# A change to a kernel

A Trainium2 kernel in Tile. Each change is traced through the code before it is run; then its result is given, and at the end why.

## The inputs

From the reference program:

~~~python
D_MODEL = 1024
BATCH = 1
SEQ = 256
DEPTH = 1
HEAD_DIM = 64
N_SWA_HEADS = 8
N_SWA_KV = 2
WINDOW = 128
BLOCK = 128
N_DSA_HEADS = 4
N_IDX_HEADS = 4
IDX_DIM = 64
TOPK_MAX = 256
N_MEM_HEADS = 4
MEM_LEN = 256
N_BRANCH = 3
D_FF = 4 * D_MODEL
ROPE_THETA = 10000.0
EPS = 1e-6
SWA_WIDTH = N_SWA_HEADS * HEAD_DIM
SWA_KV_WIDTH = N_SWA_KV * HEAD_DIM
DSA_WIDTH = N_DSA_HEADS * HEAD_DIM
MEM_WIDTH = N_MEM_HEADS * HEAD_DIM
IN_SPLITS = (SWA_WIDTH, SWA_KV_WIDTH, SWA_KV_WIDTH,
             DSA_WIDTH, HEAD_DIM, HEAD_DIM,
             N_IDX_HEADS * IDX_DIM, IDX_DIM, N_IDX_HEADS,
             MEM_WIDTH, N_BRANCH * D_MODEL)
D_IN = sum(IN_SPLITS)
DEPTH_2 = 2
N_A_LAYERS = DEPTH_2 // 2
N_B_LAYERS = DEPTH_2 - N_A_LAYERS
DN_ALPHA = (2.0 * DEPTH_2) ** 0.25
DN_BETA = (8.0 * DEPTH_2) ** -0.25
LN_EPS = 1e-5
FFN_DIM = int(math.ceil(8 * D_MODEL / 3 / 256)) * 256
SGU_HIDDEN = 4 * D_MODEL
SGU_HALF = SGU_HIDDEN // 2
SGU_GROUPS = 8
SGU_CHUNK = 128
N_HEADS = 16
def setup_inputs(seed=0):
    out = dict(first_inputs(seed))
    for name, value in second_inputs(seed + 1).items():
        if name != "x":
            out[name + "_2"] = value
    return out
def setup_inputs(seed=0):
    import zlib
    import numpy as np
    out = dict(_drawn_inputs(seed))
    spreads = {}
    factors = {'g_mix': 3.291,
     'b_gate': 8.0,
     'sinks': 23.624,
     'g_mem': 8.0,
     'g_mlp': 3.131,
     'g_final': 2.758,
     'rel_table_2': 4.062,
     'sgu_ln_g_2': 8.0,
     'sgu_ln_b_2': 51.02,
     'sgu_b_s_2': 4.737,
     'cmp_b1_2': 22.891}
    for name, (base, spread) in spreads.items():
        noise = np.random.default_rng([zlib.crc32(name.encode()), seed]).standard_normal(out[name].shape)
        drawn = base * np.exp(spread * noise) if base else spread * noise
        out[name] = jnp.asarray(drawn.astype(out[name].dtype))
    for name, factor in factors.items():
        out[name] = (out[name] * factor).astype(out[name].dtype)
    return out
~~~

## The kernel

This version passes the check below. Parts that the changes do not touch are left out, as marked.

~~~python
import math
from contextlib import ExitStack
import numpy as np
import concourse.bass as bass
import concourse.tile as tile
from concourse import mybir
import concourse._compat as _compat
def _quiet(msg, *args, **kwargs):
    pass
_compat.warn_once_per_call_stack = _quiet
_compat.log.warn_once_per_call_stack = _quiet
try:
    bass.log.warn_once_per_call_stack = _quiet
except Exception:
    pass
F32 = mybir.dt.float32
F32R = mybir.dt.float32r
I32 = mybir.dt.int32
AF = mybir.ActivationFunctionType
OP = mybir.AluOpType
AX = mybir.AxisListType
S = 256
D = 1024
KT = 8
EPS = 1e-6
LN_EPS = 1e-5
ALPHA = float(np.float32(4.0 ** 0.25))
BIG = 1e30
REPL = -3e38
class Null:
    def __getattr__(self, n):
        return self
    def __call__(self, *a, **k):
        return self
    def __getitem__(self, i):
        return self
    def __enter__(self):
        return self
    def __exit__(self, *a):
        return False
def flat(t):
    return t.rearrange("p a b -> p (a b)")
def consts():
# ... lines 44 to 53 left out
    hot = np.zeros((128, 384))
# ... lines 55 to 69 left out
class Stream:
    def __init__(self, nc, raw, hi, lo, specs, ahead_dma, ahead_prep):
        self.nc, self.raw, self.hi, self.lo = nc, raw, hi, lo
        self.dry = specs is None
        self.specs = [] if self.dry else specs
        self.i = self.nd = self.np = 0
        self.ad, self.ap = ahead_dma, ahead_prep
        self.r, self.t = {}, {}
    def load(self):
        ap, a, b = self.specs[self.nd]
        r = self.raw.tile([128, a, b], F32, name="wr")
        self.nc.sync.dma_start(r, ap)
        self.r[self.nd] = r
        self.nd += 1
    def prep(self):
# ... lines 85 to 87 left out
        for i in range(2):
            v = r[:, i * a // 2:(i + 1) * a // 2]
            h = self.hi.tile([128, a // 2, b], F32R, name="wh")
            l = self.lo.tile([128, a // 2, b], F32R, name="wl")
# ... lines 92 to 96 left out
    def pump(self):
        if self.dry:
            return
        n = len(self.specs)
        while self.nd < min(n, self.i + self.ad):
            self.load()
        while self.np < min(n, self.i + self.ap):
            self.prep()
    def get(self, w, r0, nk, c0, c1, pump=True):
        if self.dry:
            ap = w[r0:r0 + nk * 128, c0:c1].rearrange("(k p) n -> p k n", p=128)
            self.specs.append((ap, nk, c1 - c0))
            return [(Null(), Null()), (Null(), Null())]
        self.i += 1
        if pump or self.np < self.i:
            self.pump()
        return self.t.pop(self.i - 1)
class Ker:
    def __init__(self, tc, nc, I, C, ccols, out, specs):
        self.tc, self.nc, self.I, self.C, self.cc, self.out, self.specs = tc, nc, I, C, ccols, out, specs
        self.dry = specs is None
    def pool(self, name, bufs=1, **k):
        return Null() if self.dry else self.tc.tile_pool(name=name, bufs=bufs, **k)
    def run(self, stop=None):
        self.stop = stop
        with ExitStack() as es:
            P = lambda n, b=1, **k: es.enter_context(self.pool(n, b, **k))
# ... lines 124 to 133 left out
    def bank(self, tag="u"):
        return self.ps.tile([128, 512], F32, name=tag, tag=tag)
    def big(self, shape, dt=F32):
        return self.bp.tile(shape, dt, name="big", tag="big")
    def med(self, shape, dt=F32):
        return self.mp.tile(shape, dt, name="med", tag="med")
    def t2(self, shape, dt=F32):
        return self.tp.tile(shape, dt, name="t2", tag="t2")
    def small(self, n=1, name="s"):
        return self.sm.tile([128, n], F32, name=f"{name}{n}", tag=f"{name}{n}")
    def new_xT(self):
        return self.big([128, KT, S], F32R), self.big([128, KT, S], F32R)
    def load_cst(self, n, pool):
        a, b = self.cc[n]
        self.c[n] = pool.tile([128, b - a], F32, name="c_" + n)
        self.nc.scalar.dma_start(self.c[n], self.C[:, a:b])
    def cst(self, n):
        return self.c[n]
    def col(self, n, k):
        g, r = self.vec[n]
        return self.vt[g][:, r + k:r + k + 1]
    def dump(self, name, rows):
        if self.stop == name:
            for t in range(2):
                self.nc.sync.dma_start(self.out[0, t * 128:(t + 1) * 128], rows(t))
            return True
    def const(self):
# ... lines 161 to 164 left out
        self.ident = self.cst("ident")
        self.vec, self.vt = {}, []
        for g, names in enumerate((("ln_g_2", "ln_b_2", "g_mix", "g_mem", "g_mlp", "g_final"),
# ... lines 168 to 179 left out
            t = self.cp.tile([128, 128], F32, name=f"vt{g}")
            nc.vector.tensor_copy(t[:, :r], ps[:, :r])
            self.vt.append(t)
    def mm3(self, out, lh, ll, rh, rl, start, stop, **k):
        mm = self.nc.tensor.matmul
        mm(out, lh, rh, start=start, stop=False, **k)
        mm(out, lh, rl, start=False, stop=False, **k)
        mm(out, ll, rh, start=False, stop=stop, **k)
    def up(self, w, xh, xl, ps):
        for f in range(2):
            o = ps[:, f * S:(f + 1) * S]
            fs = slice(f * 128, (f + 1) * 128)
            for k in range(KT):
                wh, wl = w[k // 4]
                self.mm3(o, wh[:, k % 4, fs], wl[:, k % 4, fs], xh[:, k], xl[:, k], k == 0, k == KT - 1)
    def row(self, ws, xh, xl, out, t):
        ts = slice(t * 128, (t + 1) * 128)
        k = 0
        nk = KT // len(ws)
        for wh, wl in ws:
            for i in range(nk):
                self.mm3(out, xh[:, k, ts], xl[:, k, ts], wh[:, i], wl[:, i], k == 0, k == KT - 1)
                k += 1
    def down(self, w, hh, hl, acc, t, first, last):
        ts = slice(t * 128, (t + 1) * 128)
        mm = self.nc.tensor.matmul
        for k, (wh, wl) in enumerate(w):
            st, en = first and k == 0, last and k == 1
            for a, b, s, e in ((hh, wh, st, False), (hh, wl, False, False), (hl, wh, False, en)):
                for n in range(2):
                    mm(acc[t][n], a[:, k, ts], b[:, 0, n * 512:(n + 1) * 512], start=s, stop=e)
    def down_last(self, ws, hs, acc, t):
        ts = slice(t * 128, (t + 1) * 128)
        for n, c0, c1 in ((0, 0, 512), (1, 0, 256), (1, 256, 512)):
            for i, (w, (hh, hl)) in enumerate(zip(ws, hs)):
                for k, (wh, wl) in enumerate(w):
                    ns = slice(n * 512 + c0, n * 512 + c1)
                    self.mm3(acc[t][n][:, c0:c1], hh[:, k, ts], hl[:, k, ts], wh[:, 0, ns], wl[:, 0, ns], False,
                             i == 1 and k == 1, skip_group_check=c0 > 0)
    def split(self, h, l, x):
        self.nc.scalar.copy(h, x)
        self.nc.vector.tensor_sub(l, x, h.bitcast(F32))
    def rsqrt(self, nh):
        nc = self.nc
        y, a = self.small(name="nwy"), self.small(name="nwa")
        nc.vector.tensor_scalar(y.bitcast(I32), nh.bitcast(I32), -0.5, 519526879.0, op0=OP.mult, op1=OP.add)
        for _ in range(3):
            nc.vector.tensor_scalar(a, y, y, nh, op0=OP.mult, op1=OP.mult)
            nc.vector.tensor_scalar(y, a, 1.5, y, op0=OP.add, op1=OP.mult)
        return y
    def rms_rows(self, x, n, part=None):
        nc = self.nc
        mv, nh = self.stats(x, D, part), self.small(name="nh")
        nc.vector.tensor_scalar(nh, mv[:, 0:1], mv[:, 0:1], mv[:, 1:2], op0=OP.mult, op1=OP.add)
        nc.vector.tensor_scalar(nh, nh, -0.5, -0.5 * EPS, op0=OP.mult, op1=OP.add)
        y = self.rsqrt(nh)
        for h in range(2):
            hs = slice(h * 512, (h + 1) * 512)
            nc.vector.tensor_scalar(n[:, hs], x[:, hs], y, None, op0=OP.mult)
    def stats(self, x, width, part=None):
        nc = self.nc
        cuts = [0, 512, 768, 1024] if width == D else list(range(0, width + 1, 512))
        m = len(cuts) - 1
        st, mv = self.small(m * 6, "bst"), self.small(2, "bmv")
        for i, (c0, c1) in enumerate(zip(cuts, cuts[1:])):
            if part:
                part(c0, c1)
            nc.vector.bn_stats(st[:, 6 * i:6 * i + 6], x[:, c0:c1])
        nc.vector.bn_aggr(mv, st)
        return mv
    def ln_rows(self, x, width, part=None):
        nc = self.nc
        mv, nh = self.stats(x, width, part), self.small(name="nh")
        nc.vector.tensor_scalar(nh, mv[:, 1:2], -0.5, -0.5 * LN_EPS, op0=OP.mult, op1=OP.add)
        y = self.rsqrt(nh)
        for c in range(0, width, 512):
            nc.vector.tensor_scalar(x[:, c:c + 512], x[:, c:c + 512], mv[:, 0:1], y, op0=OP.subtract, op1=OP.mult)
# ... lines 257 to 259 left out
        ts = slice(t * 128, (t + 1) * 128)
# ... lines 261 to 296 left out
    def accs(self):
        return [[self.bank("acc") for _ in range(2)] for _ in range(2)]
    def ff(self, x, ups, act, wd, acc, hooks={}):
        nc, W = self.nc, self.W
# ... lines 301 to 303 left out
        c1 = 256 * m
        def dn(c, pump=True):
            return W.get(wd, c * 256, 2, 0, D, pump)
        nk = KT // m
        ws = [W.get(ups[0], 0, nk, 0, c1)]
# ... lines 309 to 352 left out
        ws = [dn(n - 2), dn(n - 1)]
# ... lines 354 to 357 left out
    def relu2(self, p, _, rows):
        nc = self.nc
        r = self.t2([128, 512], F32)
        y = self.t2([128, 512], F32)
        nc.scalar.activation(r, p, AF.Relu)
        nc.vector.tensor_mul(y, r, r)
        return y
    def swiglu(self, p, p3, rows):
        nc = self.nc
        n = 256 if rows else 512
        r = self.t2([128, 512], F32)
        y = self.t2([128, 512], F32)
        nc.scalar.activation(r[:, :n], p, AF.Silu)
        nc.vector.tensor_mul(y[:, :n], p3, r[:, :n])
        return y[:, :n]
    def hl(self):
        return (self.t2([128, 2, S], F32R), self.t2([128, 2, S], F32R))
    def rope_tables(self, p):
        nc, I = self.nc, self.I
        pos = p.tile([128, 2], I32, name="pos")
        nc.scalar.dma_start(pos, I["positions"].rearrange("o (t p) -> p (o t)", p=128))
        posf = p.tile([128, 2], F32, name="posf")
        nc.vector.tensor_copy(posf, pos)
        r = p.tile([128, 2, 32], F32, name="ang")
        q = p.tile([128, 2, 32], F32, name="angq")
# ... lines 383 to 394 left out
        cosT = p.tile([128, 2, 64], F32, name="cosT")
        sinT = p.tile([128, 2, 64], F32, name="sinT")
# ... lines 397 to 402 left out
        return cosT, sinT
    def rope(self, P, c0, nh, out, tmp, o0=0, paired=False):
        nc = self.nc
        n = nh * 64
        for t in range(2):
# ... lines 408 to 422 left out
            nc.vector.tensor_add(out[:, t, o0:o0 + n], out[:, t, o0:o0 + n], tmp[:, t, o0:o0 + n])
    def pair_T(self, src, dst, scale=1.0):
        ps = self.bank()
        for t in range(2):
            self.nc.tensor.transpose(ps[:, t * 128:(t + 1) * 128], src(t), self.ident)
        self.nc.scalar.activation(dst, ps[:, :S], AF.Copy, scale=scale)
    def rms_T(self, x, t, g, xT):
        n = self.med([128, D])
        self.rms_rows(x, n)
        self.norm_T(n, t, lambda k: self.col(g, k), None, xT)
    def heads(self, H, nk, score, mask, init, nm, den, vop):
        nc = self.nc
        nb = nk // 128
        G = min(H, 8 // nb)
        po = self.bank("acc")
        for h0 in range(0, H, G):
            PT = self.med([128, 8, 128])
            for h in range(h0, h0 + G):
# ... lines 441 to 447 left out
                else:
                    src = self.t2([128, 256], F32)[:, :nk]
                    nc.vector.tensor_tensor_reduce(src, ps[:, :nk], mask(h), 1.0, init(h), op0=OP.add, op1=OP.min,
                                                   accum_out=m)
                nc.scalar.activation(e[:, :nk], src, AF.Exp, bias=m, scale=-1.0, accum_out=den[:, h:h + 1])
                for b in range(nb):
                    i = (h - h0) * nb + b
                    if i % 4 == 0:
                        pt = self.bank("acc")
                    nc.tensor.transpose(pt[:, (i % 4) * 128:(i % 4 + 1) * 128], e[:, b * 128:(b + 1) * 128],
                                        self.ident)
                    if i % 4 == 3:
                        dst = flat(PT[:, i - 3:i + 1])
                        if (i // 4) % 2:
                            nc.vector.tensor_copy(dst, pt)
                        else:
                            nc.scalar.copy(dst, pt)
            for h in range(h0, h0 + G):
                for b in range(nb):
                    nc.tensor.matmul(po[:, h * 64:(h + 1) * 64], PT[:, (h - h0) * nb + b], vop(h, b),
                                     start=b == 0, stop=b == nb - 1)
        return po
    def attention(self, units, score_bank, pts):
        nc = self.nc
        groups = []
        for u in units:
            nb = u[0] // 128
            if groups and groups[-1][0][0] == u[0] and len(groups[-1]) * nb < 4:
                groups[-1].append(u)
            else:
                groups.append([u])
        es, PTs = {}, {}
        def front(i):
            e = es[i] = self.t2([128, 512])
            for j, (nk, score, mask, init, nm, den, v, out, done) in enumerate(groups[i]):
                ps = score_bank()
                score(ps[:, :nk])
                ej = e[:, j * nk:(j + 1) * nk]
                if mask is None:
                    nc.vector.tensor_reduce(nm, ps[:, :nk], axis=AX.X, op=OP.min)
                    src = ps[:, :nk]
                else:
                    nc.vector.tensor_tensor_reduce(ej, ps[:, :nk], mask, 1.0, init, op0=OP.add, op1=OP.min,
                                                   accum_out=nm)
                    src = ej
                nc.scalar.activation(ej, src, AF.Exp, bias=nm, scale=-1.0, accum_out=den)
        def middle(i):
            e, pt = es.pop(i), pts[i % 2]
            n = len(groups[i]) * groups[i][0][0]
            for c in range(0, n, 128):
                nc.tensor.transpose(pt[:, c:c + 128], e[:, c:c + 128], self.ident)
            PT = PTs[i] = self.t2([128, 512])
            if i % 3 == 0:
                nc.vector.tensor_copy(PT[:, :n], pt[:, :n])
            else:
                nc.scalar.copy(PT[:, :n], pt[:, :n])
        def back(i):
            PT = PTs.pop(i)
            c = 0
            for nk, score, mask, init, nm, den, v, out, done in groups[i]:
                nb = nk // 128
                for b in range(nb):
                    nc.tensor.matmul(out, PT[:, c:c + 128], v(b), start=b == 0, stop=b == nb - 1)
                    c += 128
                if done:
                    done()
        n = len(groups)
        for i in range(n + 3):
            if i < n:
                front(i)
            if 0 <= i - 2 < n:
                middle(i - 2)
            if 0 <= i - 3 < n:
                back(i - 3)
    def scale_heads(self, out, po, f, H):
        v = lambda a: a.rearrange("p (h d) -> p h d", d=64)
        self.nc.vector.tensor_mul(v(out), v(po), f[:, :, None].to_broadcast([128, H, 64]))
    def rows_T(self, rows, t, nt, oh, ol, step=1, tag="acc"):
        nc = self.nc
        ts = slice(t * 128, (t + 1) * 128)
        for j0 in range(0, nt, 4):
            m = min(4, nt - j0)
            ps = self.bank(tag)
            for j in range(m):
                nc.tensor.transpose(ps[:, j * 128:(j + 1) * 128], rows[:, (j0 + j) * 128:(j0 + j + 1) * 128], self.ident)
            v = ps.rearrange("p (j s) -> p j s", s=128)[:, :m, ::step]
            o = oh[:, j0:j0 + m, ts]
            nc.scalar.copy(o, v)
            nc.vector.tensor_sub(ol[:, j0:j0 + m, ts], v, o.bitcast(F32))
    def proj_out(self, wd, h, acc, hooks={}):
        W = self.W
        n = wd.shape[0] // 256
        dn = lambda c: W.get(wd, c * 256, 2, 0, D)
        hs = h(0)
        for c in range(n - 2):
            w = dn(c)
            nxt = h(c + 1)
            for t in range(2):
                self.down(w, *hs, acc, t, c == 0, False)
            hs = nxt
        hs = [hs, h(n - 1)]
        ws = [dn(n - 2), dn(n - 1)]
        for t in range(2):
            yield
            self.down_last(ws, hs, acc, t)
        yield
# ... lines 554 to 567 left out
    def rms_bound(self, R, acc, g, name, last):
        nc = self.nc
        X = self.big([128, 2, D])
# ... lines 571 to 573 left out
        def A(t):
            def part(c0, c1):
                nc.vector.tensor_add(X[:, t, c0:c1], acc[t][c0 // 512][:, c0 % 512:(c1 - 1) % 512 + 1], R[:, t, c0:c1])
            n[t] = self.med([128, D])
            self.rms_rows(X[:, t], n[t], part)
        def B(t):
            self.norm_T(n[t], t, lambda k: self.col(g, k), None, xT)
        def C(t):
            if last:
                nc.vector.scalar_tensor_tensor(X[:, t], n[t], ALPHA, gB, op0=OP.mult, op1=OP.mult)
        return A, B, C, X, xT
    def bcast(self, row, name):
        t = self.gp.tile([128, row.shape[1]], F32, name=name)
        self.nc.scalar.dma_start(t, row.to_broadcast([128, row.shape[1]]))
        return t
    def ln_bound(self, R, acc, layer, i, scale, last=False):
# ... lines 590 to 593 left out
        X = None if last else self.big([128, 2, D])
# ... lines 595 to 598 left out
        def A(t):
            r[t] = self.med([128, D])
            def part(c0, c1):
                nc.vector.scalar_tensor_tensor(r[t][:, c0:c1], acc[t][c0 // 512][:, c0 % 512:(c1 - 1) % 512 + 1], scale,
                                               R[:, t, c0:c1], op0=OP.mult, op1=OP.add)
            self.ln_rows(r[t], D, part)
        def B(t):
            if last:
                nc.vector.tensor_mul(r[t], r[t], gB)
                nc.vector.tensor_add(r[t], r[t], bB)
                nc.sync.dma_start(self.out[0, t * 128:(t + 1) * 128], r[t])
                return
            self.norm_T(r[t], t, lambda k: self.col("ln_g_2", o + k), lambda k: self.col("ln_b_2", o + k), xT)
        def C(t):
            if last:
                return
            nc.vector.scalar_tensor_tensor(X[:, t], r[t], ALPHA, gB, op0=OP.mult, op1=OP.mult)
            nc.vector.tensor_add(X[:, t], X[:, t], bB)
        return A, B, C, X, xT
    def ffn(self, x, layer, i, acc, hooks={}):
        I = self.I
        return self.ff(x, [I["ffn_w1_2"][layer, i], I["ffn_w3_2"][layer, i]], self.swiglu, I["ffn_w2_2"][layer, i],
                       acc, hooks)
    def chain(self, R, mgh, mgl):
        I = self.I
        acc = self.accs()
        s = self.proj_out(I["w_out"][0], lambda c: (mgh[:, 2 * c:2 * c + 2], mgl[:, 2 * c:2 * c + 2]), acc)
        next(s)
        def step(s, bound, make):
            A, B, C, X, x = bound
            acc = self.accs() if make else None
            nxt = make(x, acc) if make else None
            self.weave(s, A, B, C, nxt)
            return nxt, X, x, acc
        s, X, x, acc = step(s, self.rms_bound(R, acc, "g_mlp", "x1", False), lambda x, acc: self.ff(
            x, [I["w_mlp_in"][0]], self.relu2, I["w_mlp_out"][0], acc))
        if self.dump("x1", lambda t: X[:, t]):
            return
        s, X, x, acc = step(s, self.rms_bound(X, acc, "g_final", "b1", True), lambda x, acc: self.ffn(x, 0, 0, acc))
        if self.dump("ab1", lambda t: X[:, t]):
            return
        s, X, x, acc = step(s, self.ln_bound(X, acc, 0, 0, 0.5), lambda x, acc: self.sgu(x, acc))
        if self.dump("ah0", lambda t: X[:, t]):
            return
        s, X, x, acc = step(s, self.ln_bound(X, acc, 0, 1, 1.0), lambda x, acc: self.ffn(x, 0, 1, acc))
        if self.dump("ah1", lambda t: X[:, t]):
            return
        s, X, x, acc = step(s, self.ln_bound(X, acc, 0, 2, 0.5), lambda x, acc: self.kv_ffn(x, acc))
        if self.dump("ah2", lambda t: X[:, t]):
            return
        s, X, x, acc = step(s, self.ln_bound(X, acc, 1, 0, 0.5), lambda x, acc: self.nsa(x, acc))
        if self.dump("ah3", lambda t: X[:, t]):
            return
        s, X, x, acc = step(s, self.ln_bound(X, acc, 1, 1, 1.0), lambda x, acc: self.ffn(x, 1, 1, acc))
# ... lines 653 to 655 left out
    def sgu(self, x, acc):
        nc, I, W = self.nc, self.I, self.W
        w_in = I["sgu_w_in_2"][0]
        H = 2048
        wT = self.med([128, 8, 128])
        ws = self.med([128, 8, 128])
# ... lines 662 to 671 left out
        def vrow(ws, j, t):
            ps = self.bank()
            self.row(ws, *x, ps, t)
            nc.scalar.activation(v[t][:, j * 512:(j + 1) * 512], ps, AF.Gelu)
        def vw(j):
            c = H + j * 512
            return W.get(w_in, 0, 4, c, c + 512) + W.get(w_in, 512, 4, c, c + 512)
        ws = W.get(w_in, 0, 4, H, H + 512)
        yield
        ws = ws + W.get(w_in, 512, 4, H, H + 512, False)
# ... lines 682 to 703 left out
        def mixed(c):
            ps = self.bank()
            for f in range(2):
                for t in range(2):
                    o = f * S + t * 128
                    nc.tensor.matmul(ps[:, o:o + 128], v[t][:, (2 * c + f) * 128:(2 * c + f + 1) * 128], wT[:, c],
                                     start=True, stop=True)
            y = self.t2([128, 512], F32)
            nc.vector.tensor_add(y.rearrange("p (n t) -> p n t", n=4), ps.rearrange("p (n t) -> p n t", n=4),
                                 bs[:, c:c + 1].to_broadcast([128, 4, 128]))
            nc.vector.tensor_mul(y, y, flat(u[c // 4][:, 2 * (c % 4):2 * (c % 4) + 2]))
            h, l = self.hl()
            self.split(flat(h), flat(l), y)
            return h, l
        yield from self.proj_out(I["sgu_w_out_2"][0], mixed, acc)
    def toeplitz(self):
        nc, I = self.nc, self.I
        rel = self.p2.tile([32, 16], F32, name="rel")
        nc.scalar.dma_start(rel, I["rel_table_2"])
        self.load_cst("hot", self.p2)
        ps = self.bank()
        nc.tensor.matmul(ps[:16, :384], rel, self.cst("hot")[:32], start=True, stop=True)
        f = self.med([16, 384])
        nc.vector.memset(f[:, 256:], BIG)
        nc.vector.tensor_scalar(f[:, :256], ps[:16, :256], -1.0, None, op0=OP.mult)
        scr = self.dp.tile([16, 384], F32, name="scr")
        nc.scalar.dma_start(scr, f)
        out = []
        for i in range(2):
            tp = self.big([128, 8, 256])
            if not self.dry:
                src = bass.AP(tensor=scr.tensor, offset=scr.offset + i * 8 * 384, ap=[[1, 128], [384, 8], [1, 256]])
                nc.scalar.dma_start(tp, src)
            out.append(tp)
        return out
    def kv_ffn(self, x, acc):
        nc, I, W = self.nc, self.I, self.W
# ... lines 741 to 743 left out
        kvs = [kvc, self.kv[:, 0], self.kv[:, 1]]
        def row(ws, j, t):
            ps = self.bank()
            self.row(ws, *x, ps, t)
            nc.scalar.copy(kvs[j][:, t], ps)
        def ld(j):
            return W.get(kvw, 0, 4, j * 512, (j + 1) * 512) + W.get(kvw, 512, 4, j * 512, (j + 1) * 512)
        ws = W.get(kvw, 0, 4, 0, 512)
        yield
        ws = ws + W.get(kvw, 512, 4, 0, 512, False)
# ... lines 754 to 761 left out
        self.kT = self.big([128, 2, 4, S])
        def heads_T(slot, put):
            d = self.med([128, 2, 4, 2, 64])
            for t in range(2):
                src = kvs[slot // 2][:, t, slot % 2 * 256:(slot % 2 + 1) * 256].rearrange("p (g d) -> p g d", g=4)
                nc.vector.tensor_copy(d[:, t], src[:, :, None, :].to_broadcast([128, 4, 2, 64]))
            for a in range(2):
                ps = self.bank()
                for g in range(2):
                    for t in range(2):
                        nc.tensor.transpose(ps[:, g * S + t * 128:g * S + (t + 1) * 128],
                                            d[:, t, 2 * a + g].rearrange("p a b -> p (a b)"), self.ident)
                put(a, ps.rearrange("p (g s) -> p g s", g=2))
        for slot in (2, 4):
            heads_T(slot, lambda a, ps: nc.scalar.copy(self.kT[:, slot // 2 - 1, 2 * a:2 * a + 2], ps))
        pe = self.p2.tile([128, 2, 16], F32, name="pe")
        per = self.med([32, 128])
        nc.scalar.dma_start(per, I["cmp_pe_2"].rearrange("s (j a) d -> (s j) (a d)", a=2))
        ps = self.bank()
        nc.tensor.transpose(ps[:, :32], per, self.ident[:32, :32])
        nc.vector.tensor_copy(flat(pe), ps[:, :32])
        self.w2 = self.p2.tile([128, 2, 2, 64], F32, name="w2")
        self.w2d = self.p2.tile([128, 2, 2, 64], F32, name="w2d")
# ... lines 785 to 789 left out
        for slot in range(2):
            T = self.med([128, 4, S])
            def put(a, ps):
                gs = slice(2 * a, 2 * a + 2)
                nc.scalar.copy(T[:64, gs], ps[:64])
                nc.vector.tensor_copy(T[64:, gs, :S - 1], ps[64:, :, 1:])
# ... lines 796 to 805 left out
        def compress():
            hid = []
            for s in range(2):
                w1 = I["cmp_w1_2"][s]
                ws = W.get(w1, 0, 8, 0, 256) + W.get(w1, 1024, 8, 0, 256)
                ps = self.bank()
                fh, fo = fl[0][:, s], fl[1][:, s]
                for f in range(2):
                    k = 0
                    for wh, wl in ws:
                        for i in range(4):
                            fs = slice(f * 128, (f + 1) * 128)
                            self.mm3(ps[:, f * 60:(f + 1) * 60], wh[:, i, fs], wl[:, i, fs], fh[:, k], fo[:, k],
                                     k == 0, k == 15)
                            k += 1
                h = self.p2.tile([128, 2, 60], F32, name=f"hid{s}")
                for f in range(2):
                    nc.scalar.activation(h[:, f], ps[:, f * 60:(f + 1) * 60], AF.Gelu, bias=self.col("cmp_b1_2", 2 * s + f))
                hid.append(h)
            self.kcT = self.p2.tile([128, 60], F32, name="kcT")
            ps = self.bank()
            for f in range(2):
                nc.tensor.matmul(ps[:, :60], self.w2d[:, f].rearrange("p a b -> p (a b)"), hid[0][:, f],
                                 start=f == 0, stop=f == 1)
            nc.vector.tensor_copy(self.kcT, ps[:, :60])
            hr = self.med([128, 2, 4, 4, 32])
            nc.vector.memset(hr, 0.0)
            for f in range(2):
                for r in range(4):
                    nc.vector.tensor_copy(hr[:, f, :, r, :15], hid[1][:, f].rearrange("p (g n) -> p g n", g=4))
            self.vc = self.p2.tile([128, 4, 4, 64], F32, name="vc")
            nc.vector.memset(self.vc, 0.0)
            ps = self.bank()
            for g in range(4):
                for f in range(2):
                    nc.tensor.matmul(ps[:, g * 64:(g + 1) * 64], hr[:, f, g].rearrange("p a b -> p (a b)"),
                                     self.w2[:, 1, f], start=f == 0, stop=f == 1)
            for r in range(4):
                rs = slice(32 * r, 32 * r + 32)
                nc.vector.tensor_copy(self.vc[rs, :, r], ps[rs, :256].rearrange("p (g d) -> p g d", g=4))
        f = self.ffn(x, 1, 0, acc, {2: compress})
        for _ in range(3):
            next(f)
        yield from f
    def nsa(self, x, acc):
        nc, I, W = self.nc, self.I, self.W
        wq = I["nsa_w_qg_2"][0]
        qT = self.big([128, KT, S])
        tp = self.toeplitz()
        ws = W.get(wq, 0, 4, 0, 512)
        yield
        ws = ws + W.get(wq, 512, 4, 0, 512, False)
        rows = []
        for t in range(2):
            ps = self.bank()
            self.row(ws, *x, ps, t)
            r = self.t2([128, 512], F32)
            nc.scalar.copy(r, ps)
            rows.append(r)
            yield
        W.pump()
        def put(f, ps):
            nc.scalar.activation(flat(qT[:, f:f + 2]).rearrange("p (a s) -> p a s", s=128),
                                 ps.rearrange("p (a s) -> p a s", s=128)[:, :, ::-1], AF.Copy, scale=-0.125)
        for c in range(2, 4):
            ws = W.get(wq, 0, KT, c * 256, (c + 1) * 256)
            ps = self.bank()
            self.up(ws, *x, ps)
            put(2 * c, ps)
        for c in range(2):
            ps = self.bank()
            for f in range(2):
                for t in range(2):
                    o = f * S + t * 128
                    nc.tensor.transpose(ps[:, o:o + 128], rows[t][:, (2 * c + f) * 128:(2 * c + f + 1) * 128], self.ident)
            put(2 * c, ps)
        ws = W.get(wq, 0, KT, 1024, 1072)
        gn = self.p2.tile([128, 2, 48], F32, name="gn")
        ga = self.p2.tile([128, 2, 48], F32, name="ga")
        for t in range(2):
            ps = self.bank()
            self.row(ws, *x, ps[:, :48], t)
            nc.scalar.activation(gn[:, t], ps[:, :48], AF.Exp, scale=-1.0)
            ps = self.bank()
            nc.tensor.matmul(ps[:, :48], self.cst("anti"), gn[:, t], start=True, stop=True)
            nc.vector.tensor_copy(ga[:, t], ps[:, :48])
        nc.vector.tensor_scalar(ga, ga, 1.0, None, op0=OP.add)
        nc.vector.reciprocal(ga, ga)
        oh, ol = self.big([128, KT, S], F32R), self.big([128, KT, S], F32R)
        hb = lambda h: slice(64 * (h % 2), 64 * (h % 2) + 64)
        ec = self.p2.tile([128, 16, 32], F32, name="ec")
        nc.vector.memset(ec, 0.0)
        for t in range(2):
            ts = slice(t * 128, (t + 1) * 128)
            nk = (t + 1) * 128
            nn = 15 if t else 7
            c0 = 31 if t else 159
            gt = ga[:, t].rearrange("p (h b) -> p h b", b=3)
            orow = self.med([128, D])
            sc = self.t2([128, 16, 15], F32)
            for e in range(2):
                ps = self.bank()
                for j in range(8):
                    nc.tensor.matmul(ps[:, j * 16:j * 16 + nn], qT[64 * e:64 * e + 64, j, ts],
                                     self.kcT[64 * e:64 * e + 64, (j // 2) * 15:(j // 2) * 15 + nn], start=True, stop=True)
                v = ps[:, :128].rearrange("p (h n) -> p h n", n=16)
                for i in range(2):
                    nc.vector.tensor_add(sc[:, 8 * i + e:8 * i + e + 7:2, :nn], v[:, 4 * i:4 * i + 4, :nn],
                                         tp[i][:, e::2, c0:c0 + 16 * (nn - 1) + 1:16])
            nm, den = self.small(16, "nmc"), self.small(16, "denc")
            nc.vector.tensor_reduce(nm, sc[:, :, :nn], axis=AX.X, op=OP.min)
            nc.vector.tensor_sub(sc[:, :, :nn], sc[:, :, :nn], nm[:, :, None].to_broadcast([128, 16, nn]))
            nc.scalar.activation(ec[:, :, :nn], sc[:, :, :nn], AF.Exp, scale=-1.0)
            nc.vector.tensor_reduce(den, ec[:, :, :nn], axis=AX.X, op=OP.add)
            nc.vector.reciprocal(den, den)
            if t == 0:
                nc.vector.tensor_scalar(den, den, self.cst("rowok"), None, op0=OP.mult)
            nc.vector.tensor_mul(den, den, gt[:, :, 0])
            pt = self.bank()
            for g in range(4):
                nc.tensor.transpose(pt[:, g * 128:(g + 1) * 128], ec[:, 4 * g:4 * g + 4].rearrange("p a b -> p (a b)"), self.ident)
            pc = self.t2([128, 4, 128], F32)
            nc.vector.tensor_copy(flat(pc), pt)
            for i in range(2):
                po = self.bank()
                for g in range(2):
                    nc.tensor.matmul(po[:, g * S:(g + 1) * S], pc[:, 2 * i + g],
                                     self.vc[:, 2 * i + g].rearrange("p a b -> p (a b)"), start=True, stop=True)
                self.scale_heads(orow[:, i * 512:(i + 1) * 512], po, den[:, 8 * i:8 * i + 8], 8)
            units = []
            for b in range(2):
                for i in range(2):
                    nm, den = self.small(8, "nm"), self.small(8, "den")
                    po = acc[i][0]
                    def done(b=b, i=i, den=den, po=po):
                        rc = self.small(8, "rc")
                        nc.vector.reciprocal(rc, den)
                        nc.vector.tensor_mul(rc, rc, gt[:, 8 * i:8 * i + 8, 1 + b])
                        tmp = self.t2([128, 512], F32)
                        self.scale_heads(tmp, po, rc, 8)
                        os_ = orow[:, i * 512:(i + 1) * 512]
                        nc.vector.tensor_add(os_, os_, tmp)
                    for h in range(8):
                        hh = 8 * i + h
                        units.append((
                            nk, lambda o, hh=hh, b=b: nc.tensor.matmul(
                                o, qT[hb(hh), hh // 2, ts], self.kT[hb(hh), b, hh // 4, :nk], start=True, stop=True),
                            tp[i][:, h, 256 - nk:], BIG, nm[:, h:h + 1], den[:, h:h + 1],
                            lambda kb, hh=hh, b=b: self.kv[:, b, kb, 256 + (hh // 4) * 64:320 + (hh // 4) * 64],
                            po[:, h * 64:(h + 1) * 64], done if h == 7 else None))
            self.attention(units, self.bank, (acc[0][1], acc[1][1]))
            self.rows_T(orow, t, KT, oh, ol, -1, "u")
        yield from self.proj_out(I["nsa_w_o_2"][0], lambda c: (oh[:, 2 * c:2 * c + 2], ol[:, 2 * c:2 * c + 2]), acc)
    def mixers(self, p):
        nc, I, W = self.nc, self.I, self.W
        w_in, wm = I["w_in"][0], I["w_mem_kv"][0]
        R = self.big([128, 2, D])
# ... lines 963 to 968 left out
        sink = p.tile([128, 8], F32, name="sink")
        nc.scalar.dma_start(sink, I["sinks"].to_broadcast([128, 8]))
        nsink = p.tile([128, 8], F32, name="nsink")
        nc.vector.tensor_scalar(nsink, sink, -1.0, None, op0=OP.mult)
        x = self.new_xT()
        for t in range(2):
            self.rms_T(R[:, t], t, "g_mix", x)
        self.cosT, self.sinT = self.rope_tables(p)
        def rowproj(w, c0, c1, x, P):
            if c1 - c0 > 256:
                ws = W.get(w, 0, 4, c0, c1) + W.get(w, 512, 4, c0, c1)
            else:
                ws = W.get(w, 0, KT, c0, c1)
            for t in range(2):
                ps = self.bank()
                self.row(ws, *x, ps[:, :c1 - c0], t)
                if t:
                    nc.scalar.copy(P[:, t], ps[:, :c1 - c0])
                else:
                    nc.vector.tensor_copy(P[:, t], ps[:, :c1 - c0])
# ... lines 989 to 1004 left out
        PI = self.med([128, 2, 452])
# ... lines 1006 to 1008 left out
        vd = p.tile([128, 2, 64], F32, name="vd")
        nc.vector.tensor_copy(vd, PI[:, :, 64:128])
        qiT = p.tile([128, 2, S], F32, name="qiT")
        kiT = p.tile([128, S], F32, name="kiT")
        for j in range(2):
            self.pair_T(lambda t: Ri[:, t, j * 128:(j + 1) * 128], qiT[:, j])
        dup = p.tile([128, 2, 2, 64], F32, name="kidup")
        nc.vector.tensor_copy(dup, Ri[:, :, None, 256:320].to_broadcast([128, 2, 2, 64]))
        self.pair_T(lambda t: flat(dup[:, t]), kiT)
        wi = p.tile([128, 2, 4], F32, name="wi")
        nc.vector.tensor_scalar(wi, PI[:, :, 448:452], 1.0 / 16, None, op0=OP.mult)
        isc = p.tile([128, 384], F32, name="isc")
        madd = p.tile([128, 384], F32, name="madd")
        TK = [(0, 0, 128), (1, 128, 256)]
        for t, o, nk in TK:
# ... lines 1024 to 1043 left out
        kd = p.tile([128, 2, 64], F32, name="kd")
        self.rope(PI, 0, 1, kd, self.med([128, 2, 64]))
        dup2 = p.tile([128, 2, 2, 64], F32, name="kddup")
        nc.vector.tensor_copy(dup2, kd[:, :, None, :].to_broadcast([128, 2, 2, 64]))
        kdT = p.tile([128, S], F32, name="kdT")
        self.pair_T(lambda t: flat(dup2[:, t]), kdT)
        PM = self.med([128, 2, 512])
# ... lines 1051 to 1053 left out
        ksT = p.tile([128, S], F32, name="ksT")
        self.pair_T(lambda t: Rk[:, t], ksT)
        vs = p.tile([128, 2, 128], F32, name="vs")
# ... lines 1057 to 1059 left out
        qdT = p.tile([128, 2, S], F32, name="qdT")
        for j in range(2):
            self.pair_T(lambda t: Rd[:, t, j * 128:(j + 1) * 128], qdT[:, j], -0.125)
        PQ = self.med([128, 2, 512])
# ... lines 1064 to 1072 left out
        mkT = p.tile([128, 2, S], F32, name="mkT")
        qmT = p.tile([128, 2, S], F32, name="qmT")
        mv = p.tile([128, 2, S], F32, name="mv")
        w = W.get(wm, 0, KT, 0, 256)
        ps = self.bank()
# ... lines 1078 to 1081 left out
        ps = self.bank()
        self.up(w, *x, ps)
        nc.scalar.activation(flat(qmT), ps, AF.Copy, scale=-0.125)
# ... lines 1085 to 1092 left out
                def score(h, out):
                    q, k = qk(h, t)
                    nc.tensor.matmul(out, q, k[:, :nk], start=True, stop=True)
# ... lines 1096 to 1151 left out
_INS = ['x', 'mem', 'positions', 'g_mix', 'w_in', 'b_gate', 'sinks', 'g_mem', 'w_mem_kv', 'w_proj_swa', 'w_proj_dsa',
# ... lines 1153 to 1155 left out
def program(nc, arrays, stop=None):
    aps = {}
    for name, a in arrays.items():
        aps[name] = nc.dram_tensor(f"in_{name}_dram", a.shape, mybir.dt.from_np(a.dtype), kind="ExternalInput").ap()
    out = nc.dram_tensor("out_0_dram", (1, S, D), F32, kind="ExternalOutput").ap()
    _, cols = consts()
    C = aps.pop("consts")
    specs = Ker(Null(), Null(), aps, C, cols, out, None).run(stop)
    with tile.TileContext(nc) as tc:
        Ker(tc, nc, aps, C, cols, out, specs).run(stop)
def kernel(**inputs):
    import concourse.bacc as bacc
    from concourse.bass_utils import run_bass_kernel_spmd
    arrays = {n: np.ascontiguousarray(inputs[n]) for n in _INS}
    arrays["consts"] = consts()[0]
    nc = bacc.Bacc("TRN2", target_bir_lowering=False, num_devices=1)
    program(nc, arrays)
    r = run_bass_kernel_spmd(nc, [{f"in_{n}_dram": a for n, a in arrays.items()}], core_ids=[0])
    return r.results[0]["out_0_dram"]
~~~

## The check

Each version is built for the chip and then run in the instruction-level simulator with its race detector on. The run must end, and the outputs must be finite and agree with the reference within bounds. A version can fail by a data race, a semaphore race, a deadlock, NaN or inf, wrong values, a read of memory that it has not written, or a refusal by the build. The simulator fills memory that was never written with NaN and refuses most reads of bytes that still belong to an earlier tile. Tile gives a tile its slot at its first write; tiles of one tag take their slots in the order in which the code first writes them, while other ready work may be reordered; a deadlock over slots is found when the kernel is built.

## Change 1, to the kernel above

~~~diff
--- before.py
+++ after.py
@@ -467,7 +467,7 @@
                     nc.tensor.matmul(po[:, h * 64:(h + 1) * 64], PT[:, (h - h0) * nb + b], vop(h, b),
                                      start=b == 0, stop=b == nb - 1)
         return po
-    def attention(self, units, score_bank, pts):
+    def attention(self, units, score_bank, pts, side=iter(())):
         nc = self.nc
         groups = []
         for u in units:
@@ -519,6 +519,9 @@
                 middle(i - 2)
             if 0 <= i - 3 < n:
                 back(i - 3)
+            next(side, None)
+        for _ in side:
+            pass
     def scale_heads(self, out, po, f, H):
         v = lambda a: a.rearrange("p (h d) -> p h d", d=64)
         self.nc.vector.tensor_mul(v(out), v(po), f[:, :, None].to_broadcast([128, H, 64]))
@@ -720,9 +723,10 @@
         nc, I = self.nc, self.I
         rel = self.p2.tile([32, 16], F32, name="rel")
         nc.scalar.dma_start(rel, I["rel_table_2"])
-        self.load_cst("hot", self.p2)
+        hot = self.med([128, 384])
+        nc.scalar.dma_start(hot, self.C[:, self.cc["hot"][0]:self.cc["hot"][1]])
         ps = self.bank()
-        nc.tensor.matmul(ps[:16, :384], rel, self.cst("hot")[:32], start=True, stop=True)
+        nc.tensor.matmul(ps[:16, :384], rel, hot[:32], start=True, stop=True)
         f = self.med([16, 384])
         nc.vector.memset(f[:, 256:], BIG)
         nc.vector.tensor_scalar(f[:, :256], ps[:16, :256], -1.0, None, op0=OP.mult)
@@ -822,12 +826,15 @@
                 for f in range(2):
                     nc.scalar.activation(h[:, f], ps[:, f * 60:(f + 1) * 60], AF.Gelu, bias=self.col("cmp_b1_2", 2 * s + f))
                 hid.append(h)
-            self.kcT = self.p2.tile([128, 60], F32, name="kcT")
+            self.kcB = self.p2.tile([128, 4, 2, 16], F32, name="kcB")
+            nc.vector.memset(self.kcB, 0.0)
             ps = self.bank()
             for f in range(2):
                 nc.tensor.matmul(ps[:, :60], self.w2d[:, f].rearrange("p a b -> p (a b)"), hid[0][:, f],
                                  start=f == 0, stop=f == 1)
-            nc.vector.tensor_copy(self.kcT, ps[:, :60])
+            for e in range(2):
+                hs = slice(64 * e, 64 * e + 64)
+                nc.vector.tensor_copy(self.kcB[hs, :, e, :15], ps[hs, :60].rearrange("p (g n) -> p g n", g=4))
             hr = self.med([128, 2, 4, 4, 32])
             nc.vector.memset(hr, 0.0)
             for f in range(2):
@@ -867,11 +874,17 @@
         def put(f, ps):
             nc.scalar.activation(flat(qT[:, f:f + 2]).rearrange("p (a s) -> p a s", s=128),
                                  ps.rearrange("p (a s) -> p a s", s=128)[:, :, ::-1], AF.Copy, scale=-0.125)
-        for c in range(2, 4):
-            ws = W.get(wq, 0, KT, c * 256, (c + 1) * 256)
-            ps = self.bank()
-            self.up(ws, *x, ps)
-            put(2 * c, ps)
+        ws = W.get(wq, 0, KT, 1024, 1072)
+        gn = self.p2.tile([128, 2, 48], F32, name="gn")
+        ga = self.p2.tile([128, 2, 48], F32, name="ga")
+        for t in range(2):
+            ps = self.bank()
+            self.row(ws, *x, ps[:, :48], t)
+            nc.scalar.activation(gn[:, t], ps[:, :48], AF.Exp, scale=-1.0)
+        ps = self.bank()
+        nc.tensor.matmul(ps[:, :96], self.cst("anti"), flat(gn), start=True, stop=True)
+        nc.vector.tensor_scalar(flat(ga), ps[:, :96], 1.0, None, op0=OP.add)
+        nc.vector.reciprocal(ga, ga)
         for c in range(2):
             ps = self.bank()
             for f in range(2):
@@ -879,82 +892,91 @@
                     o = f * S + t * 128
                     nc.tensor.transpose(ps[:, o:o + 128], rows[t][:, (2 * c + f) * 128:(2 * c + f + 1) * 128], self.ident)
             put(2 * c, ps)
-        ws = W.get(wq, 0, KT, 1024, 1072)
-        gn = self.p2.tile([128, 2, 48], F32, name="gn")
-        ga = self.p2.tile([128, 2, 48], F32, name="ga")
-        for t in range(2):
-            ps = self.bank()
-            self.row(ws, *x, ps[:, :48], t)
-            nc.scalar.activation(gn[:, t], ps[:, :48], AF.Exp, scale=-1.0)
-            ps = self.bank()
-            nc.tensor.matmul(ps[:, :48], self.cst("anti"), gn[:, t], start=True, stop=True)
-            nc.vector.tensor_copy(ga[:, t], ps[:, :48])
-        nc.vector.tensor_scalar(ga, ga, 1.0, None, op0=OP.add)
-        nc.vector.reciprocal(ga, ga)
+        for c in range(2, 4):
+            ws = W.get(wq, 0, KT, c * 256, (c + 1) * 256)
+            ps = self.bank()
+            self.up(ws, *x, ps)
+            put(2 * c, ps)
         oh, ol = self.big([128, KT, S], F32R), self.big([128, KT, S], F32R)
         hb = lambda h: slice(64 * (h % 2), 64 * (h % 2) + 64)
-        ec = self.p2.tile([128, 16, 32], F32, name="ec")
-        nc.vector.memset(ec, 0.0)
-        for t in range(2):
-            ts = slice(t * 128, (t + 1) * 128)
-            nk = (t + 1) * 128
+        gt = [ga[:, t].rearrange("p (h b) -> p h b", b=3) for t in range(2)]
+        co = [self.med([128, D]) for _ in range(2)]
+        ec = [self.p2.tile([128, 16, 32], F32, name=f"ec{t}") for t in range(2)]
+        for t in range(2):
+            nc.vector.memset(ec[t], 0.0)
+        def compressed(t):
             nn = 15 if t else 7
             c0 = 31 if t else 159
-            gt = ga[:, t].rearrange("p (h b) -> p h b", b=3)
-            orow = self.med([128, D])
-            sc = self.t2([128, 16, 15], F32)
-            for e in range(2):
-                ps = self.bank()
-                for j in range(8):
-                    nc.tensor.matmul(ps[:, j * 16:j * 16 + nn], qT[64 * e:64 * e + 64, j, ts],
-                                     self.kcT[64 * e:64 * e + 64, (j // 2) * 15:(j // 2) * 15 + nn], start=True, stop=True)
-                v = ps[:, :128].rearrange("p (h n) -> p h n", n=16)
-                for i in range(2):
-                    nc.vector.tensor_add(sc[:, 8 * i + e:8 * i + e + 7:2, :nn], v[:, 4 * i:4 * i + 4, :nn],
-                                         tp[i][:, e::2, c0:c0 + 16 * (nn - 1) + 1:16])
+            e = ec[t][:, :, :nn]
+            ps = self.bank()
+            for j in range(8):
+                nc.tensor.matmul(ps[:, j * 32:(j + 1) * 32], qT[:, j, t * 128:(t + 1) * 128], flat(self.kcB[:, j // 2]),
+                                 start=True, stop=True)
+            yield
+            v = ps[:, :256].rearrange("p (h n) -> p h n", n=16)
+            for i in range(2):
+                nc.vector.tensor_add(e[:, 8 * i:8 * i + 8], v[:, 8 * i:8 * i + 8, :nn],
+                                     tp[i][:, :, c0:c0 + 16 * (nn - 1) + 1:16])
             nm, den = self.small(16, "nmc"), self.small(16, "denc")
-            nc.vector.tensor_reduce(nm, sc[:, :, :nn], axis=AX.X, op=OP.min)
-            nc.vector.tensor_sub(sc[:, :, :nn], sc[:, :, :nn], nm[:, :, None].to_broadcast([128, 16, nn]))
-            nc.scalar.activation(ec[:, :, :nn], sc[:, :, :nn], AF.Exp, scale=-1.0)
-            nc.vector.tensor_reduce(den, ec[:, :, :nn], axis=AX.X, op=OP.add)
+            nc.vector.tensor_reduce(nm, e, axis=AX.X, op=OP.min)
+            nc.vector.tensor_sub(e, e, nm[:, :, None].to_broadcast([128, 16, nn]))
+            nc.scalar.activation(e, e, AF.Exp, scale=-1.0)
+            yield
+            nc.vector.tensor_reduce(den, e, axis=AX.X, op=OP.add)
             nc.vector.reciprocal(den, den)
             if t == 0:
                 nc.vector.tensor_scalar(den, den, self.cst("rowok"), None, op0=OP.mult)
-            nc.vector.tensor_mul(den, den, gt[:, :, 0])
+            nc.vector.tensor_mul(den, den, gt[t][:, :, 0])
+            yield
             pt = self.bank()
             for g in range(4):
-                nc.tensor.transpose(pt[:, g * 128:(g + 1) * 128], ec[:, 4 * g:4 * g + 4].rearrange("p a b -> p (a b)"), self.ident)
+                nc.tensor.transpose(pt[:, g * 128:(g + 1) * 128], flat(ec[t][:, 4 * g:4 * g + 4]), self.ident)
             pc = self.t2([128, 4, 128], F32)
             nc.vector.tensor_copy(flat(pc), pt)
+            yield
             for i in range(2):
                 po = self.bank()
                 for g in range(2):
-                    nc.tensor.matmul(po[:, g * S:(g + 1) * S], pc[:, 2 * i + g],
-                                     self.vc[:, 2 * i + g].rearrange("p a b -> p (a b)"), start=True, stop=True)
-                self.scale_heads(orow[:, i * 512:(i + 1) * 512], po, den[:, 8 * i:8 * i + 8], 8)
-            units = []
+                    nc.tensor.matmul(po[:, g * S:(g + 1) * S], pc[:, 2 * i + g], flat(self.vc[:, 2 * i + g]),
+                                     start=True, stop=True)
+                self.scale_heads(co[t][:, i * 512:(i + 1) * 512], po, den[:, 8 * i:8 * i + 8], 8)
+                yield
+        def side():
+            for a, b in zip(compressed(0), compressed(1)):
+                yield
+                yield
+        units = []
+        for t in range(2):
+            ts = slice(t * 128, (t + 1) * 128)
+            nk = (t + 1) * 128
+            orow = self.med([128, D])
             for b in range(2):
                 for i in range(2):
                     nm, den = self.small(8, "nm"), self.small(8, "den")
                     po = acc[i][0]
-                    def done(b=b, i=i, den=den, po=po):
+                    def done(t=t, b=b, i=i, den=den, po=po, orow=orow):
                         rc = self.small(8, "rc")
                         nc.vector.reciprocal(rc, den)
-                        nc.vector.tensor_mul(rc, rc, gt[:, 8 * i:8 * i + 8, 1 + b])
-                        tmp = self.t2([128, 512], F32)
-                        self.scale_heads(tmp, po, rc, 8)
+                        nc.vector.tensor_mul(rc, rc, gt[t][:, 8 * i:8 * i + 8, 1 + b])
                         os_ = orow[:, i * 512:(i + 1) * 512]
-                        nc.vector.tensor_add(os_, os_, tmp)
+                        if b == 0:
+                            self.scale_heads(os_, po, rc, 8)
+                        else:
+                            tmp = self.t2([128, 512], F32)
+                            nc.vector.tensor_add(os_, os_, co[t][:, i * 512:(i + 1) * 512])
+                            self.scale_heads(tmp, po, rc, 8)
+                            nc.vector.tensor_add(os_, os_, tmp)
+                        if b and i:
+                            self.rows_T(orow, t, KT, oh, ol, -1, "u")
                     for h in range(8):
                         hh = 8 * i + h
                         units.append((
-                            nk, lambda o, hh=hh, b=b: nc.tensor.matmul(
+                            nk, lambda o, hh=hh, b=b, ts=ts, nk=nk: nc.tensor.matmul(
                                 o, qT[hb(hh), hh // 2, ts], self.kT[hb(hh), b, hh // 4, :nk], start=True, stop=True),
                             tp[i][:, h, 256 - nk:], BIG, nm[:, h:h + 1], den[:, h:h + 1],
                             lambda kb, hh=hh, b=b: self.kv[:, b, kb, 256 + (hh // 4) * 64:320 + (hh // 4) * 64],
                             po[:, h * 64:(h + 1) * 64], done if h == 7 else None))
-            self.attention(units, self.bank, (acc[0][1], acc[1][1]))
-            self.rows_T(orow, t, KT, oh, ol, -1, "u")
+        self.attention(units, self.bank, (acc[0][1], acc[1][1]), side())
         yield from self.proj_out(I["nsa_w_o_2"][0], lambda c: (oh[:, 2 * c:2 * c + 2], ol[:, 2 * c:2 * c + 2]), acc)
     def mixers(self, p):
         nc, I, W = self.nc, self.I, self.W
~~~

### Trace

1. Hunks in order.
 - `attention` gains `side`: `next(side, None)` at the end of each loop trip, then a drain.
 - `toeplitz`: "hot" moves from `p2` to a `med` tile `hot` [128, 384].
 - `compress`: `kcT` [128, 60] becomes `kcB` [128, 4, 2, 16] in `p2`, zeroed, then filled in blocks.
 - `nsa`: the gate projection (columns 1024:1072) moves ahead of the transposes and of chunks 2 and 3. `ga` is formed from one matmul of 96 columns.
 - `nsa`: two `ec` tiles, two `co` med tiles, generator `compressed(t)`, and `side()`.
 - `nsa`: units of both t go through one `attention` call, with `done` adding `co[t]` and calling `rows_T`.

2. `hot`: who writes it before the matmul? `nc.scalar.dma_start(hot, self.C[:, ...])` writes 384 columns, and `hot[:32]` reads rows 0 to 31. The table is `np.zeros((128, 384))`, so the shapes agree. No wait of `hot` depends on `f`; `f` may wait for the slot of `hot`, which the matmul frees. The slot count of `med` is in the left-out part of `run`.

3. `kcB`: `memset` covers all of it, then for e=0 partitions 0..63 get `[:, e, :15]`, and for e=1 partitions 64..127. Source `ps[hs, :60]` and destination `kcB[hs]` share partitions. The product `qT[:, j, ts]` with `flat(self.kcB[:, j // 2])` contracts 128 rows and gives 32 columns: 0..15 for head 2j, 16..31 for head 2j+1. `flat` of a [128, 2, 16] view is [128, 32]. Group j//2 matches the old `(j // 2) * 15`. Column `j*32 + 16e` is head 2j+e times 16, so `v[:, 8i:8i+8]` is heads 8i to 8i+7 against `tp[i][:, :, ...]`. The mapping holds.

4. Gates: `flat(gn)` has 96 columns, and `anti` is applied per row, so both t are handled at once. Adding 1.0 out of PSUM and the reciprocal give the old values. The `W.get` order changes, but the dry run records `specs` from the same code, so the stream stays aligned. `rows` tiles stay live in `t2` longer than nothing new requires: the chunk 0 and 1 transposes now come earlier than chunks 2 and 3.

5. `ec[t]`: columns nn..31 stay at zero from `memset`, and the scores are written over 0..nn-1, reduced, shifted and exponentiated in place. The transposes read all 32 columns per head, which are all written. This closes on `nc.vector.memset(ec[t], 0.0)`.

6. Groups in the merged unit list. For t=0, nk=128 and nb=1, and `len(groups[-1]) * nb < 4` gives groups of 4. The 32 units give groups 0..7: (b0,i0) 0,1; (b0,i1) 2,3; (b1,i0) 4,5; (b1,i1) 6,7. For t=1, nb=2 gives pairs, 16 groups, because `groups[-1][0][0] == u[0]` splits at the change of nk. Then n=24 and the loop has 27 trips. The lambdas bind `ts`, `nk`, and `done` binds `t`, `b`, `i`, `den`, `po`, `orow`, so late binding does no harm.

7. Is `co[0]` written before `done` reads it? `done` with b=1, i=0 of t=0 hangs on unit 23, the last of group 5. `back(i - 3)` reaches group 5 in loop trip i=8. There it issues `nc.vector.tensor_add(os_, os_, co[t][:, i * 512:(i + 1) * 512])` on `co[0][:, 0:512]`.

8. When does the side generator write it? `compressed` yields after the score matmuls (y1), after the exp (y2), after `den` (y3), after the `pc` copy (y4), then after each half of `co` (y5, y6). `side()` draws one pair from `zip` and then yields twice. Calls by hand:
 - Call 1 (end of trip 0): y1 for both t.
 - Call 2: only the second yield.
 - Call 3 (trip 2): y2.
 - Call 5 (trip 4): y3.
 - Call 7 (trip 6): y4.
 - Call 8 (trip 7): the second yield.
 - Call 9 (trip 8): y5, which writes `co[t][:, 0:512]`.
 - Call 11 (trip 10): y6, which writes `co[t][:, 512:1024]`.

9. Within trip 8 the order is `front(8)`, `middle(6)`, `back(5)`, then `next(side, None)`. So the read of `co[0][:, 0:512]` is emitted in `back(5)`, and call 9, with the first write of that tile through `scale_heads(co[t][:, ...])`, comes only afterwards. Could an earlier line write `co[0]`? `co = [self.med([128, D]) for _ in range(2)]` only names tiles, and no memset follows. The read comes before the tile's first write, when it has no slot of its own.

10. The second half repeats this. (b1,i1) ends in group 7, so `back(7)` is trip 10, and y6 is call 11 at the end of trip 10. That read is also ahead of its write. Dependencies follow the traced order, so the later write would be ordered after the read, not before it. Reordering of ready work cannot supply the value.

11. For t=1, (b1,i0) units are 16..23 of pairs 8..15, so their last is group 8+11=19, trip 22, long after call 11. Those reads are fine. For t=0, `orow` for b=0 is written fully by `scale_heads(os_, ...)` in trips 4 and 6 before the b=1 additions, and `rows_T` runs after both halves.

12. Other places. Live med tiles at the peak are `co[0]`, `co[1]` and one or two `orow`; the slot count is unseen. In `p2`, `c_hot` (1536 bytes) and `kcT` (240) go, while `kcB` (512 in place of it) and a second `ec` (2048) come: about 784 bytes more, with a total that cannot be formed. The compressed banks are "u", which the vector engine frees in later trips. No fault follows from the printed lines.

13. Weighing: step 9 is certain on every schedule, because it is fixed by the tracing order of the Python code. The tile `co[0]` is read one side call too early, before anything has been written to it. The forecast is a read of unwritten memory, reported either while the program is traced or as the first fault in simulation. If the builder let it through to execution, the read would meet NaN or stale bytes. A slot deadlock over `med` is only possible and rests on a hidden count.

Verdict before the run: it reads memory that it has not written, or goes out of bounds (chance of passing: 4 in 100).

### Result

The version read memory that it had not written, or went out of bounds.

~~~text
RuntimeError: Attempt to read data for sbuf tensor med_12384 (id: 1614) accessed memory that's potentially conflicting with
  - med_9886 (line 139, 
~~~

## Trying a fix

Step 9 found this fault: med_12384 is likely `co[0]`, read before its first write, so the bytes still belong to med_9886; the cut message ends after "line 139, ". Step 10's half needs the same cure. Dropping the second `yield` moves both writes ahead.

~~~diff
--- before.py
+++ after.py
@@ -945,5 +945,4 @@
             for a, b in zip(compressed(0), compressed(1)):
                 yield
-                yield
         units = []
         for t in range(2):
~~~

The halves of `co` are now written at the ends of trips 4 and 5, ahead of their reads in trips 8 and 10. Score banks and `pc` tiles are held over fewer trips, while `co` holds its two med slots longer. With `orow` that makes three med tiles at once, and four if the next `orow` does not wait. A slot deadlock or a space overrun rests on hidden counts; a pass is likelier. Chance of passing: 83 in 100.

The patched version passed the check.

The pass confirms the cure: `co` is now written ahead of its reads, within the build's slots; the patched version was not run on a chip. The pass does not show which tile `med_12384` was. The forecast named no slot count: its chance was a guess, because the pool sizes stand in left-out lines. Given up is the slower pacing: the compressed work spreads over 6 trips instead of 11. No other printed place has the slip.

## Why change 1 failed

The rule comes from the check's own text: most reads of bytes that still belong to an earlier tile are refused, and a tile gets its slot at its first write. Before the change, each t scaled the compressed result straight into `orow` before `self.attention` was called, so every addition in `done` found it written.

A chip would be harmed too: by the code, the addition precedes the product it needs, so `orow` would take stale bytes (not run).

The trace in hindsight. The verdict before the run was right. Steps 7 to 9 decided it: group 5 in trip 8, the fifth stage in call 9 after `back(5)`. Step 10's trip 10 and step 12's 784 bytes also recount.

Step 4 is false: "`rows` tiles stay live in `t2` longer". Only the 48-column gate work now precedes their transposes, where chunks 2 and 3 did before.

Step 11 is false: "units 16..23 of pairs 8..15". Eight units make four pairs, 8 to 11; its group 19 and trip 22 are right.

Step 12 is too wide: "which the vector engine frees in later trips". That holds for the score banks alone; `pt` and `po` are read in the same stage that fills them.

Step 13 left open whether tracing or simulation would report it; the message shows a refused read. The `med` slot count in steps 2 and 12 rested on left-out lines; the patched version passes with the same `med` tiles, though it holds `co` longer, which settles that doubt for its order.

To carry over. When a generator is interleaved with a software-pipelined loop, count the trip of each of its writes and the trip of each consumer's read, including which comes first inside one trip. Where the loop calls `next` once per trip, each `yield` that reaches that `next` costs one trip; a `yield` taken by an inner `zip`, as those of `compressed` are, costs none of its own.
